# A change to a kernel

A Trainium2 kernel in raw Bass. Each change is traced through the code before it is run; then its result is given, and at the end why.

## The inputs

From the reference program:

~~~python
D_MODEL = 1024
BATCH = 1
SEQ = 256
DEPTH = 2
DEC_BATCH = 8
DEC_SEQ = 4
PAST_LEN = 1024
PAGE_SIZE = 128
HEAD_DIM = 64
H_FOX = 4
H_DIL = 4
H_DELTA = 8
W_FOX = H_FOX * HEAD_DIM
W_DIL = H_DIL * HEAD_DIM
W_DELTA = H_DELTA * HEAD_DIM
FOX_QBLK = 128
FOX_FORGET_BIAS = (2.0, 5.0, 8.0, 11.0)
DIL_PATTERNS = ((128, 1), (512, 4), (2048, 16))
DIL_WIN_MAX = 2048
DELTA_CHUNK = 64
CONV_W = 4
CONV_CH = 3 * W_DELTA
IN_SIZES = (3 * W_FOX, H_FOX, 3 * W_DIL, CONV_CH, H_DELTA, H_DELTA, W_DELTA)
IN_WIDTH = 3 * W_FOX + H_FOX + 3 * W_DIL + CONV_CH + 2 * H_DELTA + W_DELTA
PEER_HEADS = 8
PEER_NKEYS = 128
PEER_EXPERTS = PEER_NKEYS * PEER_NKEYS
PEER_QDIM = 256
PEER_HALF = PEER_QDIM // 2
PEER_TOPK = 16
PEER_TOK_BLK = 256
NORM_EPS = 1e-6
L2_EPS = 1e-6
NEG_INF = -1e30
kernel_name = 'hymba_fox_dilated_gdn_peer_step'
~~~

The reference program's inputs, by name, type and shape:

~~~text
x_prompt: float32 [1, 256, 1024]
x_sample: float32 [8, 4, 1024]
cache_fox_kv: float32 [2, 80, 128, 2, 4, 64]
cache_fox_logf: float32 [2, 80, 128, 4]
cache_dil_kv: float32 [2, 8, 1024, 2, 4, 64]
state_delta: float32 [2, 8, 8, 64, 64]
state_conv: float32 [2, 8, 3, 1536]
page_table: int32 [8, 8]
norm_mix: float32 [2, 1024]
w_in: float32 [2, 1024, 3604]
b_fox_f: float32 [2, 4]
conv_w: float32 [2, 4, 1536]
a_log: float32 [2, 8]
dt_bias: float32 [2, 8]
delta_norm: float32 [2, 64]
w_out: float32 [2, 1024, 1024]
norm_ffn: float32 [2, 1024]
peer_wq: float32 [2, 1024, 2048]
peer_keys: float32 [2, 8, 2, 128, 128]
peer_u: float32 [2, 16384, 1024]
peer_v: float32 [2, 16384, 1024]
norm_final: float32 [1024]
~~~

## The kernel

This version passes the check below. Parts that the changes do not touch are left out, as marked.

~~~python
from contextlib import ExitStack
import numpy as np
import concourse.bass as bass
from concourse import mybir
from concourse.alu_op_type import AluOpType as ALU
F32 = mybir.dt.float32
U32 = mybir.dt.uint32
I32 = mybir.dt.int32
ACT = mybir.ActivationFunctionType
AX = mybir.AxisListType
P = 128
D = 1024
# ... lines 13 to 15 left out
T = 4
# ... lines 17 to 21 left out
HD = 64
# ... lines 23 to 25 left out
NH = 8
# ... lines 27 to 55 left out
        same = (r[:, None] // blk == r[None, :w] // blk)
# ... lines 57 to 89 left out
        at = 0
# ... lines 91 to 95 left out
class Banks:
    def __init__(self, filled, drained, psum):
        self.filled, self.drained, self.psum = filled, drained, psum
        self.at, self.uses, self.where = 0, [0] * 8, {}
    def plan(self, name, i, n=1, banks=None):
        got = []
        for b in banks or [(self.at + m) % 8 for m in range(n)]:
            self.at = b + 1
            got.append((b, self.uses[b]))
            self.uses[b] += 1
        self.where[(name, i)] = got
    def ap(self, name, i=0, k=0):
        return self.psum[:, self.where[(name, i)][k][0], :]
    def full_sem(self, name, i=0, k=0):
        return self.filled[self.where[(name, i)][k][0]]
    def out_sem(self, name, i=0, k=0):
        return self.drained[self.where[(name, i)][k][0]]
    def wait_free(self, eng, l, name, i=0, k=0):
        b, o = self.where[(name, i)][k]
        if l * self.uses[b] + o > 0:
            eng.wait_ge(self.drained[b], l * self.uses[b] + o)
    def wait_full(self, eng, l, name, i=0, k=0):
        b, o = self.where[(name, i)][k]
        eng.wait_ge(self.filled[b], l * self.uses[b] + o + 1)
    def wait_out(self, eng, l, name, i=0, k=0):
        b, o = self.where[(name, i)][k]
        eng.wait_ge(self.drained[b], l * self.uses[b] + o + 1)
class Signal:
    def __init__(self, sem, n, step=1):
        self.sem, self.n, self.step, self.given = sem, n, step, 0
    def by(self, ins):
        self.given += 1
        ins.then_inc(self.sem, self.step)
        return ins
    def wait(self, eng, l, k):
        eng.wait_ge(self.sem, l * (self.n * self.step) + k * self.step)
class Steps:
    def __init__(self, sem):
        self.sem, self.given = sem, 0
    def by(self, ins):
        self.given += 1
        ins.then_inc(self.sem, 1)
    def settle(self, eng):
        eng.wait_ge(self.sem, self.given)
STORES = 27
def build(nc, a, where):
    ctx = ExitStack()
    with ctx:
# ... lines 144 to 158 left out
        psum = ctx.enter_context(nc.psum_tensor("psum", [P, 8, 512], F32))
# ... lines 160 to 195 left out
        cT = pj.take(12 * LPAD).rearrange("p (c n) -> p c n", n=LPAD)
        cO = bj.take(12 * LPAD).rearrange("p (c n) -> p c n", n=LPAD)
        cOseq = cO[:, :, 3 + SEQ:LPAD].rearrange("p c (b s) -> p c b s", b=B)
        cS = bj.take(12 * N).rearrange("p (c n) -> p c n", n=N)
        crow = bj.take(CONV)
        xn = side[:, 0:2 * D].rearrange("p (s c) -> p s c", s=2)
        vrows = side[:, 2 * D:2 * D + P]
        dl, db = whole.rest(), Area(side, 0, SIDEW)
        per = [dict(zip(("attnT", "TT", "qeT", "nwT", "vb", "kd"), [dl.take(n) for n in (1024,) * 4 + (512,) * 2]))
               for _ in range(2)]
        sb2 = whole.rest()
        nwm, qem, vnm, s0 = sb2.take(2048), sb2.take(2048), sb2.take(2048), sb2.take(4096)
        GG, EX, EXI, LT = (dl.take(1024) for _ in range(4))
# ... lines 209 to 214 stand in the diff
        st = dl.take(512)
        otok = db.take(512), db.take(512), dl.take(512)
        eglT = db.take(96)
        at, ab = whole.rest(), Area(side, 0, SIDEW)
        ring = [at.take(2048).rearrange("p (k c) -> p k c", c=256) for _ in range(4)]
        KT = [at.take(2048).rearrange("p (g k) -> p g k", g=2) for _ in range(2)]
        lfr = at.take(1024).rearrange("p (g r) -> p g r", g=PAGES)
        lfb = at.take(1024).rearrange("p (t h q) -> p t h q", t=2, h=4)
        PTs = at.take(1024).rearrange("p (g r) -> p g r", g=PAGES)
        OB = at.take(512)
        QZ = ab.take(2048).rearrange("p (g b r) -> p g b r", g=2, b=B)
        QA = ab.take(256).rearrange("p (g r) -> p g r", g=2)
        SMp = [ab.take(512).rearrange("p (a k) -> p a k", a=2) for _ in range(2)]
# ... lines 228 to 264 left out
        bk = Banks(filled, drained, psum)
        sigs = {}
        def sig(name, n, step=1):
# ... lines 268 to 283 left out
        dve_step = Steps(sem("dve_step"))
# ... lines 285 to 302 left out
        state_zeroed = sig("state_zeroed", 1)
# ... lines 304 to 363 left out
        bk.plan("gl", 0)
        bk.plan("gls", 0)
        for t in range(3):
            nb = 2 if t < 2 else 1
            bk.plan("gcs", t)
            bk.plan("dec", t, nb)
            for kind in range(4):
                bk.plan("tr", (t, kind), nb)
            bk.plan("kk", t, 4 if t < 2 else 1)
            for s in LEV[t]:
                bk.plan("p1", (t, s), nb)
                if s > 1:
                    if s != LEV[t][-1]:
# ... lines 377 to 382 stand in the diff
                    bk.plan("oo", c)
                    bk.plan("st", c)
        bk.plan("vn", 4)
        bk.plan("oo", 4)
        for h in range(NH):
            bk.plan("st", 4 + h)
        for t in range(3):
            bk.plan("oT", t)
        bk.plan("S", (0, 0))
        bk.plan("S", (0, 1))
        for u in range(8):
            if u < 7:
                bk.plan("S", (u + 1, 0))
# ... lines 396 to 409 left out
        for hf in range(2):
            for t in range(3):
                bk.plan("y", 2 * t + hf)
# ... lines 413 to 477 left out
        def _(sp):
# ... lines 479 to 489 left out
            for l in range(DEPTH):
# ... lines 491 to 496 left out
                for dst, name, w in ((fbias[:, 0:4], "b_fox_f", 4), (fbias[:, 4:12], "dt_bias", 8), (alog, "a_log", 8),
                                     (dnorm, "delta_norm", HD)):
                    params_loaded.by(sp.dma_start(dst, row0(l, a[name]).to_broadcast([P, w])))
# ... lines 500 to 509 left out
                bk.wait_full(sp, l, "st", 3)
# ... lines 511 to 538 left out
        def _(pool):
# ... lines 540 to 571 left out
            for l in range(DEPTH):
# ... lines 573 to 615 left out
                pool.tensor_scalar(pidx[:, 0:1], pidx[:, 0:1], float(NPOOL), None, ALU.add).then_inc(pidx_moved, 1)
# ... lines 617 to 626 left out
        def _(pe):
            pe.wait_ge(keep_loaded, 16)
            def mm(out, lhsT, rhs, start=True, stop=True):
                return pe.matmul(out, lhsT, rhs, start=start, stop=stop)
            def transposes(l, name, i, k, pieces):
# ... lines 632 to 637 left out
                last.then_inc(bk.full_sem(name, i, k), 1)
            def norm_transposes(l, name, base, rows):
                for t, (n0, r) in enumerate(TILES):
                    xn_ready.wait(pe, l, base + t + 1)
                    for hf in range(2):
                        transposes(l, name, 2 * t + hf, 0,
                                   [rows(t)[0:r, (4 * hf + k) * P:(4 * hf + k + 1) * P] for k in range(4)])
            def token_rows(l, name, t, chunk, c0, w):
                n0, r = TILES[t]
                bk.wait_free(pe, l, name, t)
                for c in range(DC):
                    last = mm(bk.ap(name, t)[0:r, 0:w], hT[:, c, n0:n0 + r], wchunk(chunk)[:, c, c0:c0 + w],
                              c == 0, c == DC - 1)
                last.then_inc(bk.full_sem(name, t), 1)
            def feature_rows(l, chunk, i0):
                w_wait(pe, l, chunk)
                for i in range(i0, i0 + 4):
                    bk.wait_free(pe, l, "pT", i)
                    o = (i - i0) * P
                    for c in range(DC):
                        last = mm(bk.ap("pT", i)[:, 0:N], wchunk(chunk)[:, c, o:o + P], hT[:, c, :],
                                  c == 0, c == DC - 1)
                    last.then_inc(bk.full_sem("pT", i), 1)
# ... lines 661 to 698 left out
            def each_head(l, name, i, W, r, parts, ready=None):
                hpb = 512 // W if W > 32 else NH
                for k in range(NH // hpb):
                    bk.wait_free(pe, l, name, i, k)
                    if ready:
                        ready(k)
                    for hh in range(hpb):
                        h = k * hpb + hh
                        lhsT, rhs = parts(h)
                        last = mm(bk.ap(name, i, k)[0:r, hh * W:(hh + 1) * W], lhsT, rhs)
                    last.then_inc(bk.full_sem(name, i, k), 1)
            def delta_tile(l, t):
                r = W = TILES[t][1]
                q = per[t]
                le, gt = (C("le64"), C("gt64")) if t < 2 else (C("le4"), C("gt4"))
                bk.wait_free(pe, l, "gcs", t)
                mm(bk.ap("gcs", t)[0:r, 0:8], le[0:r, :], lgv[0:r, t, 4:12])
                mm(bk.ap("gcs", t)[0:r, 8:16], gt[0:r, :], lgv[0:r, t, 4:12]).then_inc(bk.full_sem("gcs", t), 1)
                gg_ready.wait(pe, l, t + 1)
                each_head(l, "dec", t, W, r, lambda h: (GG[0:r, h * W:(h + 1) * W], le[0:r, :]))
                tile_rows.wait(pe, l, t + 1)
                rows = (tok[:, t, 1, :], kb, tok[:, t, 0, :], qe)
                for kind in range(4):
                    for k in range(2 if t < 2 else 1):
                        hs = range(4 * k, 4 * k + 4) if t < 2 else range(NH)
                        transposes(l, "tr", (t, kind), k, [rows[kind][0:r, h * HD:(h + 1) * HD] for h in hs])
# ... lines 725 to 727 left out
                kqv = kq[0:HD, 0:16 * W].rearrange("p (s h w) -> p s h w", s=2, h=NH)
                hpb = 256 // W
                for k in range(NH // hpb):
                    bk.wait_free(pe, l, "kk", t, k)
                    for hh in range(hpb):
                        h = k * hpb + hh
                        last = mm(bk.ap("kk", t, k)[0:r, hh * 2 * W:(hh + 1) * 2 * W], kT[0:HD, h * W:(h + 1) * W],
                                  kqv[:, :, h, :])
                    last.then_inc(bk.full_sem("kk", t, k), 1)
                nb = 2 if t < 2 else 1
                for n, s in enumerate(LEV[t]):
# ... lines 739 to 743 left out
                        bk.wait_out(pe, l, "p1", (t, s), k)
                        if n > 1:
                            bk.wait_out(pe, l, "dt", (t, before), k)
                    lm_ready.wait(pe, l, 6 * t + n + 1)
                    each_head(l, "p1", (t, s), W, r,
                              lambda h: (LM[0:r, h * W:(h + 1) * W], T0[0:r, h * W:(h + 1) * W] if n else
                                         ident[0:r, 0:W]), t_ready)
                    if n:
                        if s != LEV[t][-1]:
                            each_head(l, "dd", (t, s), W, r, lambda h: (q["TT"][0:r, h * W:(h + 1) * W],
                                                                        P1[0:r, h * W:(h + 1) * W]), p1_ready)
                        each_head(l, "dt", (t, s), W, r, lambda h: (P1[0:r, h * W:(h + 1) * W],
                                                                    q["TT"][0:r, h * W:(h + 1) * W]), p1_ready)
# ... lines 757 to 762 stand in the diff
                rows = slice(64 * hf, 64 * hf + 64)
                if c == 0:
                    state_zeroed.wait(pe, l, 1)
                else:
                    bk.wait_out(pe, l, "st", c - 1)
                for k in range(2):
                    bk.wait_out(pe, l, "wT", t, k)
# ... lines 770 to 791 stand in the diff
                spread_ready.wait(pe, l, 1)
                bk.wait_free(pe, l, "vn", 4)
                for h in range(NH):
                    o = bk.ap("vn", 4)[0:NS, h * HD:(h + 1) * HD]
                    mm(o, q["TT"][0:NS, h * NS:(h + 1) * NS], q["vb"][0:NS, h * HD:(h + 1) * HD], True, False)
                    for b in range(B):
                        last = mm(o, nwm[0:HD, (h * B + b) * NS:(h * B + b + 1) * NS],
                                  s0[0:HD, b * 512 + h * HD:b * 512 + (h + 1) * HD], False, b == B - 1)
                last.then_inc(bk.full_sem("vn", 4), 1)
                bk.wait_free(pe, l, "oo", 4)
                bk.wait_out(pe, l, "vn", 4)
                for h in range(NH):
                    o = bk.ap("oo", 4)[0:NS, h * HD:(h + 1) * HD]
                    for b in range(B):
                        mm(o, qem[0:HD, (h * B + b) * NS:(h * B + b + 1) * NS],
                           s0[0:HD, b * 512 + h * HD:b * 512 + (h + 1) * HD], b == 0, False)
                    last = mm(o, q["attnT"][0:NS, h * NS:(h + 1) * NS], vnw[2][0:NS, h * HD:(h + 1) * HD], False, True)
                last.then_inc(bk.full_sem("oo", 4), 1)
                for h in range(NH):
                    vnm_ready.wait(pe, l, h // 4 + 1)
                    bk.wait_free(pe, l, "st", 4 + h)
                    mm(bk.ap("st", 4 + h)[0:HD, :], q["kd"][0:NS, h * HD:(h + 1) * HD],
                       vnm[0:NS, (h % 4) * 512:(h % 4 + 1) * 512]).then_inc(bk.full_sem("st", 4 + h), 1)
            def delta(l):
                gates_ready.wait(pe, l, 1)
                bk.wait_free(pe, l, "gl", 0)
                for c in range(4):
                    last = mm(bk.ap("gl")[0:HD, 8 * c:8 * c + 8], C("half")[:, 64 * (c % 2):64 * (c % 2) + 64],
                              lgv[:, c // 2, 4:12])
                last.then_inc(bk.full_sem("gl"), 1)
                gm_ready.wait(pe, l, 1)
                bk.wait_free(pe, l, "gls", 0)
                mm(bk.ap("gls")[0:HD, 0:64], ones[0:NS, 0:HD], gm[0:NS, :]).then_inc(bk.full_sem("gls"), 1)
# ... lines 825 to 833 left out
            def prompt_scores(l, u):
                g, hp, qt = u // 4, (u // 2) % 2, u % 2
                KW = P * (qt + 1)
                for ah in range(2):
# ... lines 838 to 840 left out
                    last = mm(o[:, 0:KW], qkT[po:po + 64, 4 * g + hp, qt * P:(qt + 1) * P],
                              qkT[po:po + 64, 4 * g + 2 + hp, 0:KW], True, g == 1)
                    if g == 0:
                        for kt in range(qt + 1):
                            for tt in range(kt + 1):
                                last = mm(o[:, kt * P:(kt + 1) * P], lfb[:, tt, 2 * hp + ah, :],
                                          C("neg_le") if tt == kt else C("neg_one"), False, (kt, tt) == (qt, qt))
                    last.then_inc(bk.full_sem("S", (u, ah)), 1)
            def prompt_values(l, u):
# ... lines 850 to 855 left out
                for kt in range(qt + 1):
                    last = mm(bk.ap("O", u)[:, 0:256], kvrow[:, kt, g, 256 + hp * P:256 + (hp + 1) * P],
                              PTp[u % 2][:, kt, :, :], kt == 0, kt == qt)
                last.then_inc(bk.full_sem("O", u), 1)
            def sample_attention(l, g):
# ... lines 861 to 869 left out
                if g == 0:
                    bk.wait_out(pe, l, "lfT", 0)
                    for pg in range(PAGES - 1, -1, -1):
                        if pg >= 4:
                            w = P * (pg - 3)
                            mm(banks[:, 1, 0:w], lfr[:, pg, :], C("ones_gt")[:, 1024 - w:1024], pg == 7, False)
                            mm(banks[:, 0, :], lfr[:, pg, :], C("ones_gt")[:, 0:512], pg == 7, False)
                        else:
                            w = P * (pg + 1)
                            mm(banks[:, 0, 0:w], lfr[:, pg, :], C("ones_gt")[:, 1024 - w:1024], False, False)
                def scores(b):
                    for hp in range(2):
                        for k in range(2):
# ... lines 883 to 885 left out
                            last = mm(banks[:, k, 0:w], QZ[:, hp, b, :], KT[b % 2][:, hp, 512 * k:512 * k + w],
                                      g == 1 and b == 0 and hp == 0, fin)
                            if fin:
                                last.then_inc(bk.full_sem("SS", g, k), 1)
# ... lines 890 to 901 left out
                mm(o, QA[:, 0, :], qkT[:, 4 * g + 2, SEQ:N], True, False)
                last = mm(o, QA[:, 1, :], qkT[:, 4 * g + 3, SEQ:N], False, g == 1)
                if g == 0:
                    last = mm(o, lfrn[0:NS, :], C("neg_le4")[0:NS, :], False, True)
                last.then_inc(bk.full_sem("SN", g), 1)
# ... lines 907 to 921 left out
                last.then_inc(bk.full_sem("OS", g), 1)
# ... lines 923 to 936 left out
            def out_projection(l):
# ... lines 938 to 940 left out
                for hf in range(2):
                    wo_loaded[hf].wait(pe, l, 1)
                    for t, (n0, r) in enumerate(TILES):
                        bk.wait_free(pe, l, "y", 2 * t + hf)
# ... lines 945 to 947 left out
                        last.then_inc(bk.full_sem("y", 2 * t + hf), 1)
            def retrieval(l):
# ... lines 950 to 952 left out
                for g in range(4):
                    wq_loaded[g].wait(pe, l, 1)
                    for i in range(4 * g, 4 * g + 4):
# ... lines 956 to 959 left out
                        last.then_inc(bk.full_sem("qf", i), 1)
# ... lines 961 to 963 left out
                    for t, (n0, r) in enumerate(TILES[0:2]):
                        bk.wait_free(pe, l, "sc", (t, g))
                        for k in range(4):
                            i = 4 * g + k
                            last = mm(bk.ap("sc", (t, g))[0:r, k * P:(k + 1) * P], qTf[:, i, n0:n0 + r],
                                      keysT[:, i, :])
                        last.then_inc(bk.full_sem("sc", (t, g)), 1)
                    if g == 0:
                        bk.wait_free(pe, l, "scs")
                    for k in range(4):
                        i = 4 * g + k
                        last = mm(bk.ap("scs")[NS * g:NS * g + NS, k * P:(k + 1) * P], qTf[:, i, SEQ:N],
                                  keysT[:, i, :])
                last.then_inc(bk.full_sem("scs"), 1)
            def expert_sums(l):
                for t in range(3):
# ... lines 980 to 983 left out
                    for n in own:
                        for k in range(TOPK):
# ... lines 986 to 988 left out
                            for hf in range(2):
                                last = mm(psum[0:m, YB[t][hf], :], diag[i % ND][:, 0:m],
                                          vbuf[i % NV][:, 512 * hf:512 * hf + 512],
# ... lines 992 to 1006 left out
        def _(act):
            def out_of(l, name, i, k, dst, src, func=ACT.Copy, scale=1.0):
                bk.wait_full(act, l, name, i, k)
                act.activation(dst, src, func, scale=scale).then_inc(bk.out_sem(name, i, k), 1)
# ... lines 1011 to 1013 left out
            def project(l):
# ... lines 1015 to 1021 left out
                last.then_inc(bk.out_sem("csT"), 1)
                for t, (n0, r) in enumerate(TILES):
                    bk.wait_full(act, l, "fv", t)
                    act.activation(kvrow[0:r, t, 0, 256:512], bk.ap("fv", t)[0:r, 0:256], ACT.Copy)
                    act.activation(fraw[0:r, 4 * t:4 * t + 4], bk.ap("fv", t)[0:r, 256:260], ACT.Copy)\
                        .then_inc(bk.out_sem("fv", t), 1)
                for t, (n0, r) in enumerate(TILES):
                    out_of(l, "ba", t, 0, baraw[0:r, 16 * t:16 * t + 16], bk.ap("ba", t)[0:r, 0:16])
                    out_of(l, "z", t, 0, zrow[0:r, t, :], bk.ap("z", t)[0:r, :], ACT.Silu)
# ... lines 1031 to 1036 left out
                for i in range(8):
                    out_of(l, "pT", i, 0, qkT[:, i, :], bk.ap("pT", i)[:, 0:N], scale=0.125 if i % 4 < 2 else 1.0)
                for t, (n0, r) in enumerate(TILES):
                    out_of(l, "ktok", t, 0, kvrow[0:r, t, :, 0:256],
                           bk.ap("ktok", t)[0:r, :].rearrange("p (g c) -> p g c", g=2))
                for t, (n0, r) in enumerate(TILES):
                    out_of(l, "dv", t, 0, kvrow[0:r, t, 1, 256:512], bk.ap("dv", t)[0:r, 0:256])
                def conv_in(i0):
                    for i in range(i0, i0 + 4):
                        bk.wait_full(act, l, "pT", i)
                        act.activation(cT[:, i - 8, 3:3 + SEQ], bk.ap("pT", i)[:, 0:SEQ], ACT.Copy)
                        act.activation(seq[:, i - 8, :, 3:7], bk.ap("pT", i)[:, SEQ:N].rearrange(
                            "p (b s) -> p b s", b=B), ACT.Copy).then_inc(bk.out_sem("pT", i), 1)
# ... lines 1050 to 1059 left out
                for t, (n0, r) in enumerate(TILES):
                    out_of(l, "tk", (0, t), 0, tok[0:r, t, 0, :], bk.ap("tk", (0, t))[0:r, :])
                conv_in(16)
                conv_silu(1)
                for t, (n0, r) in enumerate(TILES):
                    out_of(l, "tk", (1, t), 0, tok[0:r, t, 1, :], bk.ap("tk", (1, t))[0:r, :])
                for i in range(3):
                    out_of(l, "craw", i, 0, crow[0:59, 512 * i:512 * i + 512], bk.ap("craw", i)[0:59, :])
                conv_silu(2)
                for t, (n0, r) in enumerate(TILES):
                    out_of(l, "tk", (2, t), 0, tok[0:r, t, 2, :], bk.ap("tk", (2, t))[0:r, :])
            def delta_tile(l, t):
                r = W = TILES[t][1]
                q = per[t]
                nb = 2 if t < 2 else 1
                bw = 512 if t < 2 else 256
                out_of(l, "gcs", t, 0, egv[0:r, t, :], bk.ap("gcs", t)[0:r, 0:16], ACT.Exp)
                ms_ready.wait(act, l, 3 + t + 1)
                root_ready.by(act.activation(qkss[0:r, :], qkss[0:r, :], ACT.Sqrt))
                for k in range(nb):
                    out_of(l, "dec", t, k, EX[0:r, 512 * k:512 * k + bw], bk.ap("dec", t, k)[0:r, 0:bw], ACT.Exp)
                dsts = (kT, kq, kq[:, NH * W:], q["qeT"])
                for kind in range(4):
                    for k in range(nb):
                        out_of(l, "tr", (t, kind), k, dsts[kind][0:HD, 512 * k:512 * k + bw],
                               bk.ap("tr", (t, kind), k)[0:HD, 0:bw])
                for s in LEV[t][1:]:
                    for k in range(nb):
                        out_of(l, "p1", (t, s), k, P1[0:r, 512 * k:512 * k + bw], bk.ap("p1", (t, s), k)[0:r, 0:bw])
# ... lines 1089 to 1103 stand in the diff
                out_of(l, "oo", 4, 0, otok[2][0:NS, :], bk.ap("oo", 4)[0:NS, :])
                for t, (n0, r) in enumerate(TILES):
                    ms_ready.wait(act, l, 6 + t + 1)
                    root_ready.by(act.activation(ms[0:r, 0:8], ms[0:r, 0:8], ACT.Sqrt))
                for t, (n0, r) in enumerate(TILES):
                    out_of(l, "oT", t, 0, mixT[:, 4:8, n0:n0 + r],
                           bk.ap("oT", t)[:, 0:4 * r].rearrange("p (c n) -> p c n", c=4))
            def attention(l):
                for u in range(8):
                    g, hp, qt = u // 4, (u // 2) % 2, u % 2
                    KW = P * (qt + 1)
                    negmax_ready.wait(act, l, u + 1)
                    for ah in range(2):
# ... lines 1117 to 1121 left out
                    out_of(l, "PT", u, 0, PTp[u % 2][:, 0:qt + 1, :, :], bk.ap("PT", u)[:, 0:nt * P].rearrange(
# ... lines 1123 to 1127 left out
                    last.then_inc(bk.out_sem("O", u), 1)
# ... lines 1129 to 1131 left out
                for pg in range(PAGES):
                    last = act.activation(rep[:, pg], lf[:, pg][:, :, :, None].to_broadcast([P, B, 4, 4]), ACT.Copy)
                last.then_inc(bk.out_sem("lfT"), 1)
                for g in range(2):
                    w4 = (512, 512) if g == 0 else (512, 128)
                    for b in range(B):
                        for hp in range(2):
                            out_of(l, "kTs", (g, b), 2 * hp, KT[b % 2][:, hp, 0:512], bk.ap("kTs", (g, b), 2 * hp)[:, :])
                    s_negmax.wait(act, l, g + 1)
                    if g == 0:
                        for k in range(2):
                            bk.wait_full(act, l, "SS", 0, k)
                            act.activation(PRs[:, 512 * k:512 * k + 512], psum[:, k, :], ACT.Exp, bias=mneg[:, 0:1],
                                           accum_out=den[:, k:k + 1]).then_inc(bk.out_sem("SS", 0, k), 1)
# ... lines 1146 to 1150 left out
                    for k in range(2):
                        w = w4[k]
                        out_of(l, "PTs", g, k, PTs[:, 4 * k:4 * k + w // P, :],
                               bk.ap("PTs", g, k)[:, 0:w].rearrange("p (g r) -> p g r", r=P))
                    out_of(l, "PTs", g, 2, PTn[0:NS, :], bk.ap("PTs", g, 2)[0:NS, 0:P])
# ... lines 1156 to 1158 left out
                    last.then_inc(bk.out_sem("OS", g), 1)
            def retrieval(l):
                for i in range(4):
                    out_of(l, "kyT", i, 0, keysT[:, 4 * i:4 * i + 4, :],
# ... lines 1163 to 1165 left out
                for t, (n0, r) in enumerate(TILES):
                    out_of(l, "xT_ffn", 2 * t + 1, 0, hT[:, 4:8, n0:n0 + r],
                           bk.ap("xT_ffn", 2 * t + 1)[:, 0:4 * r].rearrange("p (c n) -> p c n", c=4))
                for g in range(4):
                    for i in range(4 * g, 4 * g + 4):
                        out_of(l, "qf", i, 0, qTf[:, i, :], bk.ap("qf", i)[:, 0:N])
                    for t in range(2):
                        out_of(l, "sc", (t, g), 0, scb[t][:, 4 * g:4 * g + 4, :],
                               bk.ap("sc", (t, g)).rearrange("p (g k) -> p g k", g=4))
                out_of(l, "scs", 0, 0, scb[2], bk.ap("scs").rearrange("p (g k) -> p g k", g=4))
            def expert_weights(l):
                def softmax_top(n):
                    cols = slice(n * TOPK, n * TOPK + TOPK)
# ... lines 1179 to 1182 left out
                for n, (t, h) in enumerate(UNITS):
                    cols = slice(n * TOPK, n * TOPK + TOPK)
# ... lines 1185 to 1211 left out
        def _(dve):
            v = nc.vector
            def settle():
                dve_step.settle(dve)
            def step(ins):
                dve_step.by(ins)
                settle()
            def tt(out, in0, in1, op):
                return v.tensor_tensor(out, in0, in1, op)
# ... lines 1221 to 1226 left out
            def row_scale(l, n, t, r, junk):
                step(v.tensor_tensor_reduce(junk, x[0:r, t, :], x[0:r, t, :], 1.0, 0.0, ALU.mult, ALU.add,
                                            ms[0:r, t:t + 1]))
                ms_ready.by(ts(ms[0:r, t:t + 1], ms[0:r, t:t + 1], 1.0 / D, ALU.mult, EPS, ALU.add))
                root_ready.wait(dve, l, n + t + 1)
                step(v.reciprocal(ms[0:r, t:t + 1], ms[0:r, t:t + 1]))
            def mix_norm(l, between):
# ... lines 1234 to 1240 left out
                for t, (n0, r) in enumerate(TILES):
                    for hf in range(2):
                        bk.wait_full(dve, l, "xT_mix", 2 * t + hf)
                        tt(hT[:, 4 * hf:4 * hf + 4, n0:n0 + r],
                           bk.ap("xT_mix", 2 * t + hf)[:, 0:4 * r].rearrange("p (c n) -> p c n", c=4),
                           gain[:, 48 + 4 * hf:52 + 4 * hf][:, :, None].to_broadcast([P, 4, r]), ALU.mult)\
                            .then_inc(bk.out_sem("xT_mix", 2 * t + hf), 1)
            def ffn_norm(l):
# ... lines 1249 to 1253 left out
                for t, (n0, r) in enumerate(TILES):
                    bk.wait_full(dve, l, "xT_ffn", 2 * t)
                    v.tensor_copy(hT[:, 0:4, n0:n0 + r],
                                  bk.ap("xT_ffn", 2 * t)[:, 0:4 * r].rearrange("p (c n) -> p c n", c=4))\
                        .then_inc(bk.out_sem("xT_ffn", 2 * t), 1)
            def log1p_exp(l, y, out):
# ... lines 1260 to 1267 left out
                for n in (15, 13, 11, 9, 7, 5, 3):
                    step(stt(p12, p12, 1.0 / n, q12, ALU.add, ALU.mult))
                step(stt(p12, p12, 1.0, s12, ALU.add, ALU.mult))
                step(ts(p12, p12, 2.0, ALU.mult))
                step(stt(out, y, 0.0, p12, ALU.max, ALU.add))
            def project(l):
                pad_zeroed.by(v.memset(cT[:, :, 0:3], 0.0))
                def gains():
                    bk.wait_full(dve, l, "vecT")
                    v.tensor_copy(gain[:, 0:56], bk.ap("vecT")[:, 0:56]).then_inc(bk.out_sem("vecT"), 1)
# ... lines 1278 to 1284 left out
                fb3 = fbias[:, None, :].to_broadcast([P, 3, 12])
                stt(yv[:, :, 0:4], fraw.rearrange("p (t c) -> p t c", t=3), -1.0, fb3[:, :, 0:4], ALU.mult,
                    ALU.subtract)
                step(tt(yv[:, :, 4:12], baraw.rearrange("p (t c) -> p t c", t=3)[:, :, 8:16], fb3[:, :, 4:12],
                           ALU.add))
                log1p_exp(l, y12, lg)
                step(ts(beta, beta, 1.0, ALU.add))
                step(v.reciprocal(beta, beta))
                step(ts(lgv[:, :, 0:4], lgv[:, :, 0:4], -1.0, ALU.mult))
                gates_ready.by(stt(lgv[:, :, 4:12], lgv[:, :, 4:12], -1.0,
                                   naexp[:, None, :].to_broadcast([P, 3, 8]), ALU.mult, ALU.mult))
                def conv(s):
                    for c in range(4 * s, 4 * s + 4):
                        bk.wait_out(dve, l, "pT", 8 + c)
                    for c in range(4 * s, 4 * s + 4):
                        dve_step.by(ts(cO[:, c, 0:LOUT], cT[:, c, 0:LOUT], gain[:, c:c + 1], ALU.mult))
                    for i in range(1, 4):
                        settle()
                        for c in range(4 * s, 4 * s + 4):
                            last = stt(cO[:, c, 0:LOUT], cT[:, c, i:i + LOUT], gain[:, 12 * i + c:12 * i + c + 1],
                                       cO[:, c, 0:LOUT], ALU.mult, ALU.add)
                            (conv_done if (i, c) == (3, 4 * s + 3) else dve_step).by(last)
# ... lines 1307 to 1310 left out
            def heads(ap, w=HD):
                return ap.rearrange("p (h d) -> p h d", d=w)
            def delta_tile(l, t):
                r = W = TILES[t][1]
                q = per[t]
                nb = 2 if t < 2 else 1
                hpb = NH // nb
# ... lines 1318 to 1322 left out
                gg_ready.by(tt(heads(GG[0:r, 0:NH * W], W), gt[0:r, None, :].to_broadcast([r, NH, W]),
                               lgv[0:r, t, 4:12][:, :, None].to_broadcast([r, NH, W]), ALU.mult))
                sq = LT[0:r, :]
                step(tt(heads(sq), qk, qk, ALU.mult))
                step(v.tensor_reduce(qkss[0:r, :], heads(sq), AX.X, ALU.add))
                ms_ready.by(ts(qkss[0:r, :], qkss[0:r, :], EPS, ALU.add))
# ... lines 1329 to 1331 left out
                step(tt(qk, qk, qkss[0:r, :][:, :, None].to_broadcast([r, 16, HD]), ALU.mult))
                bk.wait_out(dve, l, "gcs", t)
                def scaled(out, rows, by):
                    return tt(heads(out[0:r, :]), heads(rows), by[:, :, None].to_broadcast([r, NH, HD]), ALU.mult)
                step(scaled(kb, tok[0:r, t, 1, :], betav[0:r, t, :]))
                scaled(q["vb"], tok[0:r, t, 2, :], betav[0:r, t, :])
# ... lines 1338 to 1342 left out
                step(tt(heads(EXI[0:r, 0:NH * W], W), heads(EX[0:r, 0:NH * W], W),
                           le[0:r, None, :].to_broadcast([r, NH, W]), ALU.mult))
                nk, hk = (4, 2) if t < 2 else (1, 8)
                for k in range(nk):
                    bk.wait_full(dve, l, "kk", t, k)
                    pair = bk.ap("kk", t, k)[0:r, 0:2 * hk * W].rearrange("p (h s w) -> p s h w", h=hk, s=2)
                    cols = slice(k * hk * W, (k + 1) * hk * W)
                    tt(heads(LT[0:r, cols], W), pair[:, 0], heads(EX[0:r, cols], W), ALU.mult)
                    tt(heads(q["attnT"][0:r, cols], W), pair[:, 1], heads(EXI[0:r, cols], W), ALU.mult)\
                        .then_inc(bk.out_sem("kk", t, k), 1)
                for k in range(nk):
                    bk.wait_out(dve, l, "kk", t, k)
                T, TT = T0[0:r, 0:NH * W], q["TT"][0:r, 0:NH * W]
                idb = ident[0:r, None, 0:W].to_broadcast([r, hpb, W])
                def level_blocks(n):
                    lm_ready.by(tt(heads(LM[0:r, 0:NH * W], W), heads(LT[0:r, 0:NH * W], W),
                                   C(f"lev{LEV[t][n]}")[0:r, None, 0:W].to_broadcast([r, NH, W]), ALU.mult))
                level_blocks(0)
                lm_ready.wait(dve, l, 6 * t + 1)
                for n, s in enumerate(LEV[t]):
                    if n == 0:
                        for k in range(nb):
                            cols = slice(k * hpb * W, (k + 1) * hpb * W)
                            tt(heads(TT[:, cols], W), idb, heads(LM[0:r, cols], W), ALU.subtract)
                            bk.wait_full(dve, l, "p1", (t, s), k)
                            tt(heads(T[:, cols], W), idb, heads(bk.ap("p1", (t, s), k)[0:r, 0:hpb * W], W),
                               ALU.subtract).then_inc(bk.out_sem("p1", (t, s), k), 1)
# ... lines 1370 to 1373 left out
                    if s != LEV[t][-1]:
                        for k in range(nb):
                            bk.wait_full(dve, l, "p1", (t, s), k)
                        level_blocks(n + 1)
                        for k in range(nb):
                            cols = slice(k * hpb * W, (k + 1) * hpb * W)
                            if n > 1:
                                bk.wait_out(dve, l, "dd", (t, LEV[t][n - 1]), k)
                            bk.wait_full(dve, l, "dd", (t, s), k)
                            tt(T[:, cols], T[:, cols], bk.ap("dd", (t, s), k)[0:r, 0:hpb * W], ALU.subtract)\
                                .then_inc(bk.out_sem("dd", (t, s), k), 1)
                    for k in range(nb):
                        cols = slice(k * hpb * W, (k + 1) * hpb * W)
                        if n > 1:
                            bk.wait_out(dve, l, "dt", (t, LEV[t][n - 1]), k)
                        bk.wait_full(dve, l, "dt", (t, s), k)
# ... lines 1390 to 1398 stand in the diff
                               lgv[0:NS, 2, 4:12][:, None, :].to_broadcast([NS, B, NH]), ALU.mult))
                delta_tile(l, 0)
# ... lines 1401 to 1414 stand in the diff
                bk.wait_out(dve, l, "wT", 2)
                bk.wait_out(dve, l, "tr", (2, 3))
                colb = C("colb").rearrange("p (b n) -> p b n", b=B)
                def per_sequence(out, src):
                    for h in range(NH):
                        last = tt(out[0:HD, h * B * NS:(h + 1) * B * NS].rearrange("p (b n) -> p b n", b=B),
                                  src[0:HD, h * NS:(h + 1) * NS][:, None, :].to_broadcast([HD, B, NS]),
                                  colb[0:HD], ALU.mult)
                    return last
                per_sequence(nwm, per[2]["nwT"])
                spread_ready.by(per_sequence(qem, per[2]["qeT"]))
                bk.wait_full(dve, l, "oo", 4)
                bk.wait_out(dve, l, "gls")
                bk.wait_out(dve, l, "vn", 4)
                s0_loaded.wait(dve, l, 8)
                step(tt(s0[0:HD, :].rearrange("p (g v) -> p g v", v=HD), s0[0:HD, :].rearrange(
                    "p (g v) -> p g v", v=HD), eglT[0:HD, 32:96][:, :, None].to_broadcast([HD, B * NH, HD]), ALU.mult))
                for hf in range(2):
                    if hf:
                        bk.wait_full(dve, l, "st", 7)
                    for h in range(4):
                        last = tt(vnm[0:NS, 512 * h:512 * h + 512].rearrange("p (b v) -> p b v", b=B),
                                  vnw[2][0:NS, (4 * hf + h) * HD:(4 * hf + h + 1) * HD][:, None, :]
                                  .to_broadcast([NS, B, HD]),
                                  C("rowb")[0:NS, :][:, :, None].to_broadcast([NS, B, HD]), ALU.mult)
                    vnm_ready.by(last)
                    for h in range(4 * hf, 4 * hf + 4):
                        bk.wait_full(dve, l, "st", 4 + h)
                        own = s0[0:HD, :].rearrange("p (b h v) -> p b h v", b=B, h=NH)[:, :, h, :]
                        tt(own, own, bk.ap("st", 4 + h)[0:HD, :].rearrange("p (b v) -> p b v", b=B), ALU.add)\
                            .then_inc(bk.out_sem("st", 4 + h), 1)
                bk.wait_out(dve, l, "st", 11)
                states_ready.by(v.memset(ms[:, 0:8], 1.0))
                states_ready.wait(dve, l, 2)
                for t, (n0, r) in enumerate(TILES):
                    for c in ((2 * t, 2 * t + 1) if t < 2 else (4,)):
                        bk.wait_out(dve, l, "oo", c)
# ... lines 1452 to 1454 left out
                    step(v.tensor_reduce(ms[0:r, 0:8], heads(sq), AX.X, ALU.add))
                    ms_ready.by(ts(ms[0:r, 0:8], ms[0:r, 0:8], 1.0 / HD, ALU.mult, EPS, ALU.add))
                    root_ready.wait(dve, l, 6 + t + 1)
                    step(v.reciprocal(ms[0:r, 0:8], ms[0:r, 0:8]))
                    step(tt(heads(o), heads(o), ms[0:r, 0:8][:, :, None].to_broadcast([r, NH, HD]), ALU.mult))
                    step(tt(heads(o), heads(o), dnorm[0:r, None, :].to_broadcast([r, NH, HD]), ALU.mult))
                    onorm_ready.by(tt(o, o, zrow[0:r, t, :], ALU.mult))
            def prompt_unit(l, u):
# ... lines 1463 to 1465 left out
                for ah in range(2):
                    S = bk.ap("S", (u, ah))
                    bk.wait_full(dve, l, "S", (u, ah))
                    if g == 0:
                        if qt:
                            v.tensor_copy(SMp[s][:, ah, 0:P], S[:, 0:P])
                        last = tt(SMp[s][:, ah, KW - P:KW], S[:, KW - P:KW], C("causal"), ALU.add)
                    else:
                        last = stt(SMp[s][:, ah, 0:KW], C("pdist")[:, qt * SEQ:qt * SEQ + KW], -SLOPES[2 * hp + ah],
                                   S[:, 0:KW], ALU.mult, ALU.add)
                    last.then_inc(bk.out_sem("S", (u, ah)), 1)
# ... lines 1477 to 1480 left out
            def prompt_probs(l, u):
# ... lines 1482 to 1486 left out
                if g:
                    step(tt(pr, pr, C("pcnt")[:, None, qt * SEQ:qt * SEQ + KW].to_broadcast([P, 2, KW]), ALU.mult))
                    step(v.tensor_reduce(dn, pr, AX.X, ALU.add))
                step(v.reciprocal(dn, dn))
                probs_ready.by(tt(pr, pr, dn[:, :, None].to_broadcast([P, 2, KW]), ALU.mult))
            def attention(l):
                lfb_ready.by(v.tensor_copy(lfb, lgv[:, 0:2, 0:4][:, :, :, None].to_broadcast([P, 2, 4, P])))
# ... lines 1494 to 1498 left out
                for g in range(2):
                    if g == 0:
                        q_zeroed.wait(dve, l, 1)
                        v.tensor_copy(lfrn[0:NS, :].rearrange("p (b h q) -> p b h q", b=B, h=4),
                                      lgv[0:NS, 2, 0:4][:, None, :, None].to_broadcast([NS, B, 4, 4]))
                    else:
                        bk.wait_full(dve, l, "SN", 0)
                    for h in range(4):
                        rows, hp = slice(64 * (h % 2), 64 * (h % 2) + 64), h // 2
                        qs = qkT[rows, 4 * g + hp, SEQ:N].rearrange("p (b q) -> p b q", b=B)
                        v.tensor_copy(QA[rows, hp, :].rearrange("p (b h q) -> p b h q", b=B, h=4)[:, :, h, :], qs)
                        last = v.tensor_copy(diag_of(rows, hp, h), qs)
# ... lines 1511 to 1513 left out
                    for b in range(B):
                        for hp in range(2):
                            k = 2 * hp + 1
                            bk.wait_full(dve, l, "kTs", (g, b), k)
                            v.tensor_copy(KT[b % 2][:, hp, 512:512 + w2], bk.ap("kTs", (g, b), k)[:, 0:w2])\
                                .then_inc(bk.out_sem("kTs", (g, b), k), 1)
# ... lines 1520 to 1522 left out
                    if g == 0:
                        tt(SNs, bk.ap("SN", 0)[:, 0:NS], C("smask"), ALU.add).then_inc(bk.out_sem("SN", 0), 1)
# ... lines 1525 to 1529 left out
                        step(v.tensor_reduce(den[:, 3:4], den[:, 0:3], AX.X, ALU.add))
                        wd = 1056
                    else:
                        wd = DILK * P + NS
                        tt(PRs[:, 0:512], psum[:, 0, :], C("sbias")[:, 0:512], ALU.add)\
                            .then_inc(bk.out_sem("SS", 1, 0), 1)
                        tt(PRs[:, 512:640], psum[:, 1, 0:128], C("sbias")[:, 512:640], ALU.add)\
                            .then_inc(bk.out_sem("SS", 1, 1), 1)
                        tt(PRs[:, 640:672], bk.ap("SN", 1)[:, 0:NS], C("sbias")[:, 640:672], ALU.add)\
                            .then_inc(bk.out_sem("SN", 1), 1)
# ... lines 1540 to 1548 left out
                    for h in range(4):
                        rows, hp = slice(64 * (h % 2), 64 * (h % 2) + 64), h // 2
# ... lines 1551 to 1553 left out
                    last.then_inc(bk.out_sem("OT", g), 1)
# ... lines 1555 to 1557 left out
            def residual(l, name, order=range(6)):
                for i in order:
                    t, hf = i // 2, i % 2
# ... lines 1561 to 1563 left out
                    tt(part, part, bk.ap(name, i)[0:r, :], ALU.add).then_inc(bk.out_sem(name, i), 1)
                for i in range(6):
                    bk.wait_out(dve, l, name, i)
            def pick(l, n):
# ... lines 1568 to 1577 left out
                dve.wait_ge(dve_step.sem, dve_step.given)
# ... lines 1579 to 1582 left out
                dve.wait_ge(dve_step.sem, dve_step.given)
# ... lines 1584 to 1586 left out
                dve.wait_ge(dve_step.sem, dve_step.given)
# ... lines 1588 to 1593 left out
                dve.wait_ge(dve_step.sem, dve_step.given)
                dve_step.by(v.max(fv[:, 0:8], cand))
                yield
                dve.wait_ge(dve_step.sem, dve_step.given)
# ... lines 1598 to 1600 left out
                dve.wait_ge(dve_step.sem, dve_step.given)
                dve_step.by(v.max(fv[:, 8:16], cand2))
                yield
                dve.wait_ge(dve_step.sem, dve_step.given)
# ... lines 1605 to 1607 left out
                dve.wait_ge(dve_step.sem, dve_step.given)
# ... lines 1609 to 1611 left out
                dve.wait_ge(dve_step.sem, dve_step.given)
# ... lines 1613 to 1615 left out
                dve.wait_ge(dve_step.sem, dve_step.given)
                dve_step.by(tt(oneh, oneh, topu[:, :, None, :].to_broadcast([P, 2, 16, 16]), ALU.mult))
                yield
                dve.wait_ge(dve_step.sem, dve_step.given)
                dve_step.by(v.tensor_reduce(ij, oneh, AX.X, ALU.add))
                yield
                dve.wait_ge(dve_step.sem, dve_step.given)
                dve_step.by(ts(ij[:, 0, :], ij[:, 0, :], 128.0, ALU.mult, float(l * EXPERTS), ALU.add))
                dve.wait_ge(dve_step.sem, dve_step.given)
                tt(expert[:, cols], ij[:, 0, :], ij[:, 1, :], ALU.add).then_inc(expert_ready, 1)
                yield
            def expert_dots(l):
                def dot(n, k):
# ... lines 1629 to 1633 left out
                    v.tensor_tensor_reduce(ubuf[i % NU], ubuf[i % NU], hrow[:, t, :], 1.0, 0.0, ALU.mult,
                                                       ALU.add, dots[:, i:i + 1]).then_inc(dot_done, 1)
# ... lines 1636 to 1688 left out
            for t, (n0, r) in enumerate(TILES):
# ... lines 1690 to 1693 left out
                ts(ms[0:r, t:t + 1], ms[0:r, t:t + 1], 1.0 / D, ALU.mult, EPS, ALU.add).then_inc(final_ms, 1)
# ... lines 1695 to 1727 left out
~~~

## The check

Each version is built for the chip and then run in the instruction-level simulator with its race detector on. The run must end, and the outputs must be finite and agree with the reference within bounds. A version can fail by a data race, a semaphore race, a deadlock, NaN or inf, wrong values, a read of memory that it has not written, or a refusal by the build. The simulator fills memory that was never written with NaN and refuses most reads of bytes that still belong to an earlier tile. The race detector takes semaphore waits and drains, with what follows from them, as order. Queue order serves between TensorE's matmuls and transposes, except in the row-tile case below; on another engine it does not order a compute instruction's write after an earlier compute instruction's read, whatever the distance. It also counts as data races, when nothing orders them, two engines on one PSUM bank and 32-partition quadrant, reads included; two matmuls from different row tiles of one tiling mode into one bank and quadrant; and two Pool instructions in which different Q7 cores both read or both write the same 16 partitions, the cores being counted from each operand's start partition. A wait on an engine's compute instruction covers its earlier compute instructions. Most reads of SBUF or PSUM bytes last written under another tensor's name are refused, padding included.

## Change 1, to the kernel above

~~~diff
--- before.py
+++ after.py
@@ -209,6 +209,7 @@
         T0, P1, kT, kq = db.take(1024), db.take(1024), db.take(1024), db.take(2048)
         kb, kbe, qe = (db.take(512) for _ in range(3))
         LM = GG
+        decayed = EXI[:, 0:512]
         per.append(dict(zip(("attnT", "TT", "qeT", "nwT", "vb", "kd"),
                         [db.take(256)] + [dl.take(n) for n in (256,) * 3 + (512,) * 2])))
         vnw = dl.take(512), db.take(512), db.take(512)
@@ -377,6 +378,8 @@
                         bk.plan("dd", (t, s), nb)
                     bk.plan("dt", (t, s), nb)
             bk.plan("wT", t, nb)
+            if t < 2:
+                bk.plan("u", t)
             if t == 1:
                 for c in range(4):
                     bk.plan("vn", c)
@@ -757,6 +760,9 @@
                 for k in range(nb):
                     bk.wait_out(pe, l, "dt", (t, LEV[t][-1]), k)
                 each_head(l, "wT", t, W, HD, lambda h: (kbe[0:r, h * HD:(h + 1) * HD], q["TT"][0:r, h * W:(h + 1) * W]))
+                if t < 2:
+                    each_head(l, "u", t, HD, r, lambda h: (q["TT"][:, h * W:(h + 1) * W],
+                                                           q["vb"][:, h * HD:(h + 1) * HD]))
             def delta_chunk(l, c):
                 t, hf = c // 2, c % 2
                 q = per[t]
@@ -770,22 +776,24 @@
                     bk.wait_out(pe, l, "tr", (t, 3), k)
                 bk.wait_free(pe, l, "vn", c)
                 for h in range(NH):
-                    o = bk.ap("vn", c)[:, h * HD:(h + 1) * HD]
-                    mm(o, q["TT"][:, h * P:(h + 1) * P], q["vb"][:, h * HD:(h + 1) * HD], True, False)
-                    last = mm(o, q["nwT"][0:HD, h * P:(h + 1) * P], st[0:HD, h * HD:(h + 1) * HD], False, True)
+                    last = mm(bk.ap("vn", c)[rows, h * HD:(h + 1) * HD],
+                              q["nwT"][0:HD, h * P + 64 * hf:h * P + 64 * hf + 64], st[0:HD, h * HD:(h + 1) * HD])
                 last.then_inc(bk.full_sem("vn", c), 1)
                 bk.wait_free(pe, l, "oo", c)
+                for h in range(NH):
+                    mm(bk.ap("oo", c)[rows, h * HD:(h + 1) * HD],
+                       q["qeT"][0:HD, h * P + 64 * hf:h * P + 64 * hf + 64], st[0:HD, h * HD:(h + 1) * HD], h == 0, False)
+                bk.wait_free(pe, l, "st", c)
                 bk.wait_out(pe, l, "vn", c)
-                for h in range(NH):
-                    o = bk.ap("oo", c)[:, h * HD:(h + 1) * HD]
-                    mm(o, q["qeT"][0:HD, h * P:(h + 1) * P], st[0:HD, h * HD:(h + 1) * HD], True, False)
-                    last = mm(o, q["attnT"][:, h * P:(h + 1) * P], vnw[t][:, h * HD:(h + 1) * HD], False, True)
-                last.then_inc(bk.full_sem("oo", c), 1)
-                bk.wait_free(pe, l, "st", c)
                 for h in range(NH):
                     last = mm(bk.ap("st", c)[0:HD, h * HD:(h + 1) * HD], q["kd"][rows, h * HD:(h + 1) * HD],
                               vnw[t][rows, h * HD:(h + 1) * HD])
                 last.then_inc(bk.full_sem("st", c), 1)
+                for h in range(NH):
+                    last = mm(bk.ap("oo", c)[rows, h * HD:(h + 1) * HD],
+                              q["attnT"][rows, h * P + 64 * hf:h * P + 64 * hf + 64],
+                              vnw[t][rows, h * HD:(h + 1) * HD], False, h == NH - 1)
+                last.then_inc(bk.full_sem("oo", c), 1)
             def delta_sample(l):
                 q = per[2]
                 s0_loaded.wait(pe, l, 8)
@@ -1089,15 +1097,15 @@
                 for k in range(nb):
                     out_of(l, "wT", t, k, q["nwT"][0:HD, 512 * k:512 * k + bw], bk.ap("wT", t, k)[0:HD, 0:bw],
                            scale=-1.0)
+                if t < 2:
+                    out_of(l, "u", t, 0, q["vb"], bk.ap("u", t))
             def delta(l):
                 out_of(l, "gl", 0, 0, eglT[0:HD, 0:32], bk.ap("gl")[0:HD, 0:32], ACT.Exp)
                 out_of(l, "gls", 0, 0, eglT[0:HD, 32:96], bk.ap("gls")[0:HD, 0:64], ACT.Exp)
                 delta_tile(l, 0)
                 delta_tile(l, 1)
-                state_zeroed.wait(act, l, 1)
                 for c in range(4):
                     t, rows = c // 2, slice(64 * (c % 2), 64 * (c % 2) + 64)
-                    out_of(l, "vn", c, 0, vnw[t][rows, :], bk.ap("vn", c)[rows, :])
                     out_of(l, "oo", c, 0, otok[t][rows, :], bk.ap("oo", c)[rows, :])
                 delta_tile(l, 2)
                 out_of(l, "vn", 4, 0, vnw[2][0:NS, :], bk.ap("vn", 4)[0:NS, :])
@@ -1390,9 +1398,7 @@
                         tt(TT[:, cols], TT[:, cols], bk.ap("dt", (t, s), k)[0:r, 0:hpb * W], ALU.subtract)\
                             .then_inc(bk.out_sem("dt", (t, s), k), 1)
             def delta(l):
-                v.memset(st[0:HD, :], 0.0)
-                v.memset(vnw[0], 0.0)
-                state_zeroed.by(v.memset(vnw[1], 0.0))
+                state_zeroed.by(v.memset(st[0:HD, :], 0.0))
                 gates_ready.wait(dve, l, 1)
                 gm_ready.by(tt(gm[0:NS, :].rearrange("p (b h) -> p b h", b=B),
                                C("rowb")[0:NS, :][:, :, None].to_broadcast([NS, B, NH]),
@@ -1401,14 +1407,21 @@
                 delta_tile(l, 1)
                 bk.wait_out(dve, l, "gl")
                 state_zeroed.wait(dve, l, 1)
+                for t in range(2):
+                    bk.wait_out(dve, l, "u", t)
                 for c in range(4):
-                    bk.wait_full(dve, l, "oo", c)
+                    t, rows = c // 2, slice(64 * (c % 2), 64 * (c % 2) + 64)
                     if c:
                         bk.wait_out(dve, l, "st", c - 1)
-                    step(tt(heads(st[0:HD, :]), heads(st[0:HD, :]),
-                               eglT[0:HD, 8 * c:8 * c + 8][:, :, None].to_broadcast([HD, NH, HD]), ALU.mult))
+                    dve_step.by(tt(heads(decayed[0:HD, :]), heads(st[0:HD, :]),
+                                   eglT[0:HD, 8 * c:8 * c + 8][:, :, None].to_broadcast([HD, NH, HD]), ALU.mult))
+                    bk.wait_full(dve, l, "vn", c)
+                    tt(vnw[t][rows, :], per[t]["vb"][rows, :], bk.ap("vn", c)[rows, :], ALU.add)\
+                        .then_inc(bk.out_sem("vn", c), 1)
+                    settle()
                     bk.wait_full(dve, l, "st", c)
-                    tt(st[0:HD, :], st[0:HD, :], bk.ap("st", c)[0:HD, :], ALU.add).then_inc(bk.out_sem("st", c), 1)
+                    tt(st[0:HD, :], decayed[0:HD, :], bk.ap("st", c)[0:HD, :], ALU.add)\
+                        .then_inc(bk.out_sem("st", c), 1)
                 bk.wait_out(dve, l, "st", 3)
                 states_ready.by(v.memset(vnm[0:NS, 0:8], 0.0))
                 delta_tile(l, 2)
~~~

### Trace

1. The hunks in order.
- Area: `decayed = EXI[:, 0:512]`, a new name on EXI's bytes.
- Plan: one more bank each for `("u", 0)` and `("u", 1)`, so later banks shift.
- PE `delta_tile`: `each_head(l, "u", ...)` computes TT.T @ vb.
- PE `delta_chunk`: vn shrinks to 64 rows and nwT only. The oo group is split into a qeT part and an attnT part, with st between them.
- ACT: copies u over `q["vb"]`; the vn copy and the `state_zeroed` wait go.
- DVE `delta`: the vnw memsets go; `state_zeroed` moves to the st memset.
- DVE loop: decays into `decayed`, adds vn to vb into vnw, then adds st.

2. Bank u. `each_head` with W = 64 takes `hpb = 512 // 64 = 8`, so there is one trip, k = 0, one bank, columns 0 to 511 and r = 128 rows. The plan gives one bank with n = 1. One `full_sem` increment meets one `out_of` increment on the drain, so `uses` and the counts agree for every layer.

3. Are the TT and vb bytes ready for u? PE waits on the last `dt` drains for all k just above, and those are DVE increments. The vb write, `scaled(q["vb"], ...)`, is earlier on DVE than those increments, and a wait on an engine's compute instruction covers its earlier compute instructions. TT and vb are therefore both covered.

4. Does ACT overwrite vb too soon? `out_of(l, "u", t, 0, q["vb"], ...)` waits on u full, and the PE reads of vb precede that increment. DVE runs `for t in range(2): bk.wait_out(dve, l, "u", t)` before reading vb in the chunk loop. Tile 2 has its own `per[2]["vb"]`, and the sample path still uses TT with that vb, untouched. Closed.

5. The removed memsets. The old attnT matmul read all 128 rows of vnw, so zeros were needed in the half not yet written. Now the st and attnT matmuls read only `vnw[t][rows, :]`. For c = 0 the rows are 0:64, for c = 1 they are 64:128, and the same again on tile 1 for c = 2 and 3. DVE writes exactly those rows and increments vn's drain, for which PE waits before st. No unwritten row is read.

6. `decayed`. Tile 1's last readers of EXI are DVE tensor ops on kk, and DVE itself waits for all kk drains. For c > 0, `wait_out("st", c - 1)` precedes the next write, which covers the previous read of `decayed`. Within a trip, `settle()` precedes the read of `decayed`. Tile 2 rewrites EXI only after `wait_out("st", 3)`. In bounds: 512 of 1024 columns.

7. The st state. DVE writes st after `wait_full("st", c)`. The vn and qeT matmuls of chunk c read st and are earlier on PE than that increment, so the reads are covered. PE's chunk c + 1 waits on st's drain c. The `oo` full wait that DVE dropped is thus not needed for st. The chunk-0 read waits on `state_zeroed`.

8. Deadlock. For c = 0: PE issues vn; DVE waits vn full, writes vnw and drains vn; PE passes `wait_out vn`, issues st and then attnT; DVE meets st full; ACT meets oo full. No wait points backwards. `wait_free("oo", c)` and `wait_free("st", c)` ask for earlier uses of their banks, and the engines that drain those come earlier in this chain. No cycle is seen.

9. Operand starts on DVE. For c = 1 the inputs are `per[0]["vb"][64:128]` in SBUF and PSUM rows 64:128, with the output on rows 64:128. One PSUM input is legal, and the quadrants agree.

10. The written bits in oo. The first qeT matmul has start = True at h = 0, and the rest have start = False. The Trainium skill's PSUM page says a first-flag matmul clears the whole 2 KiB bank on the quadrants written. Rows 0:64 or 64:128 are two whole quadrants, so heads 1 to 7 find clear bits and overwrite. The attnT matmuls then add. The values are as intended if all these run in order.

11. Is that order enough? Row tiles for c = 0: qeT has lhsT and rhs on partitions 0:64 and output rows 0:64, so tile (0, 0) of the 64 by 64 mode. attnT has lhsT `q["attnT"][0:64, ...]` and vnw rows 0:64, also tile (0, 0). Queue order serves here.

12. Chunk c = 1, `hf = 1`, `rows = slice(64, 128)`. The qeT matmul still reads `q["qeT"][0:HD, h * P + 64 : ...]` and `st[0:HD, ...]`, so row tile 0, with output rows 64:128, column tile 64. The attnT matmul reads `q["attnT"][64:128, ...]` and `vnw[0][64:128, ...]`, so row tile 64, with output rows 64:128, column tile 64. Both have K = 64 and M = 64, hence one tiling mode. Both write bank `oo, 1`, quadrants 2 and 3, with 64 columns per head. Chunk 3 repeats this on tile 1.

13. What orders the two? Between them PE has `bk.wait_free(pe, l, "st", c)`, `bk.wait_out(pe, l, "vn", c)` and eight st matmuls. The vn drain comes from DVE after vn full, and vn full was raised by the vn matmul issued before the qeT ones. It therefore says nothing about the qeT matmuls, which carry no increment. `wait_free("st", c)` looks to the bank's earlier use, also before them. The st matmuls are on row tile 64, write another bank and are not waited for. No path of waits runs from a qeT matmul's end to an attnT matmul's start.

14. Does queue order close it? The Trainium skill's TensorE page has matmuls of distinct row groups running concurrently, with starts about 4 ns apart. Its PSUM page says different row tiles may not access one bank at the same time, that software must synchronise them, and that a collision occurs at four or more columns. Here there are 64. The check grants queue order between TensorE instructions except across row tiles, so nothing closes it.

15. Was this pair in the kernel before? The old oo group joined qeT with K = 64 and attnT with K = 128. These are different tiling modes, not two row tiles of one mode. The 64-row slicing of attnT creates the pair. The vn group now has only row tile 0, and each st group has a single row tile, so neither shows the fault.

16. Weighing. Bits, state, slots and waits close; only the odd chunks' oo bank stays open. It is met on every schedule in layer 0, chunk 1, before any output is compared. The forecast is a data race between the qeT and attnT matmuls in one PSUM bank and quadrant.

Verdict before the run: it fails with a data race (chance of passing: 6 in 100).

### Result

The version failed with a data race.

~~~text
PsumBankConflict: PSUM bank conflict (core 0): PE WRITE(psum) and the earlier PE WRITE(psum) both use PSUM bank 5, partitions 64-95, and nothing orders them: the earlier instruction is PE instruction #778 and engine PE is only synchronized with PE instructions through #770. PSUM collision: two Tensor Engine matmuls from different row tiles (stationary operands at SBUF partitions 0 and 64, tiling mode 64x64) write the same PSUM bank quadrant (partitions 64-127 and 64-127) without ordering. The PE array runs different row tiles of one tiling mode concurrently; on trn2 this is NRT error 1004 (PSUM_COLLISION) at 4 or more fp32 columns per matmul and silently wrong sums at 1-2 columns.
Prior Instruction I-10215 :  PE Matmult out=[dt.float32@psum_set+265152:[[4096, 64], [1, 64]]] in=[dt.float32@arena_set+36232:[[36864, 64], [1, 64]], dt.float32@arena_set+22152:[[36864, 64], [1, 64]]] start_tensor_calc=False stop_tensor_calc=False tile_size=(64, 64) tile_position=(0, 64) 
Current Instruction I-10226 :  PE Matmult out=[dt.float32@psum_set+264704:[[4096, 64], [1, 64]]] in=[dt.float32@arena_set+2394568:[[36864, 64], [1, 64]], dt.float32@arena_set+2378504:[[36864, 64], [1, 64]]] start_tensor_calc=False stop_tensor_calc=False tile_size=(64, 64) tile_position=(64, 64) 
~~~

## Trying a fix

Steps 12 to 14 found it: #778 is chunk 1's last qeT matmul, row tile 0; the current one is its first attnT matmul, row tile 64; #770 is the last vn matmul. PE must wait on a later matmul; `st` already signals one.

~~~diff
--- before.py
+++ after.py
@@ -790,4 +790,5 @@
                               vnw[t][rows, h * HD:(h + 1) * HD])
                 last.then_inc(bk.full_sem("st", c), 1)
+                bk.wait_full(pe, l, "st", c)
                 for h in range(NH):
                     last = mm(bk.ap("oo", c)[rows, h * HD:(h + 1) * HD],
~~~

The increment sits on the eighth st matmul, issued after every qeT matmul, so PE's wait covers them before attnT starts. The count is the one DVE already awaits, and the bank's next increment follows this wait on PE, so neither a semaphore race nor a cycle appears. The plan and SBUF stay unchanged. The remaining risk is a second fault behind the first, as st full now precedes the last attnT reads. Chance of passing: 87 in 100.

The patched version passed the check.

The patched version passed, which confirms that the new wait orders the two row tiles; it was not run on a chip. It cures the fault. "PE must wait on a later matmul" is too strong: a separate bank for attnT's part would also part the tiles. The wait also stands in the even chunks, where qeT and attnT share one row tile and queue order already serves. The change otherwise stays whole.

## Why change 1 failed

Matmuls from different row tiles of one tiling mode that write one PSUM bank and quadrant need a semaphore wait or a drain to order them; queue order does not serve. The message and the Trainium skill's PSUM page state this rule. Before the change, attnT contracted over all 128 partitions, so it was no second row tile of qeT's mode.

A chip may meet this fault in the failing version: nothing orders the two matmuls, and where they overlap in time at 64 columns the PSUM page gives error 1004.

The trace in hindsight. The cause was reached. Steps 12 to 14 decided it: step 12 names the two row tiles, step 13 shows that the vn wait covers nothing after the vn matmuls, and step 14 denies queue order. Step 13 also remarks that the st matmuls are not waited for, and the patched version supplies just that wait. Step 15 took the mode difference of the old K = 64 and K = 128 matmuls as protection, which agrees with the kernel before the change passing.

To carry over. When a matmul's contraction is cut to a partition slice, compare its tiling mode and its operands' start partition with those of every other matmul writing the same PSUM bank and quadrant, and look for a wait or a drain that orders those of one mode that differ in row tile.
